# Per-token norm factors in column form (`rcol`) computed on VectorE instead of by TensorE matmuls and PSUM copies, with the waits of the column-turning step adjusted

A Trainium2 kernel in raw Bass, reviewed for correctness before it was run.

## The reference

~~~python
import jax, jax.numpy as jnp
from jax import lax
import numpy as np
D_MODEL = 1024
BATCH = 1
SEQ = 512
DEPTH = 1
N_META = 16
EPS = 1e-6
ROPE_THETA = 10000.0
GLA_HEADS = 4
GLA_DK = 64
GLA_DV = 128
GLA_LOWRANK = 16
GLA_GATE_NORM = 16.0
GLA_CHUNK = 64
DSA_HEADS = 8
DSA_HD = 64
IDX_HEADS = 8
IDX_HD = 64
TOPK_MAX = 256
Q_BLOCK = 128
D_FF = 2816
GLA_WIDTH = GLA_HEADS * GLA_DV
DSA_WIDTH = DSA_HEADS * DSA_HD
MIX_WIDTH = GLA_WIDTH + DSA_WIDTH
IN_SIZES = (GLA_HEADS * GLA_DK, GLA_HEADS * GLA_DK, GLA_WIDTH, GLA_WIDTH, GLA_LOWRANK,
            DSA_WIDTH, DSA_WIDTH, DSA_WIDTH, IDX_HEADS * IDX_HD, IDX_HD, IDX_HEADS)
IN_COLS = sum(IN_SIZES)
kernel_name = "hymba_gla_dsa_macaron"
def rmsnorm(x, g):
    x32 = x.astype(jnp.float32)
    y = x32 * lax.rsqrt(jnp.mean(x32 * x32, axis=-1, keepdims=True) + EPS)
    return (y * g.astype(jnp.float32)).astype(x.dtype)
def swiglu(h, w_gate, w_up, w_down):
    return (jax.nn.silu(h @ w_gate) * (h @ w_up)) @ w_down
def rope_tables(L, dim):
    pos = jnp.arange(L, dtype=jnp.float32)
    inv_freq = 1.0 / (ROPE_THETA ** (jnp.arange(0, dim, 2, dtype=jnp.float32) / dim))
    ang = pos[:, None] * inv_freq[None, :]
    ang = jnp.concatenate([ang, ang], axis=-1)
    return jnp.cos(ang), jnp.sin(ang)
def apply_rope(x, cos, sin):
    half = x.shape[-1] // 2
    rot = jnp.concatenate([-x[..., half:], x[..., :half]], axis=-1)
    c = cos[None, :, None, :].astype(x.dtype)
    s = sin[None, :, None, :].astype(x.dtype)
    return x * c + rot * s
def gla_mixer(q, k, v, r, a_low, w_a2, b_a, head_norm):
    B, L, _ = q.shape
    dt = q.dtype
    f32 = jnp.float32
    q = q.reshape(B, L, GLA_HEADS, GLA_DK).astype(f32) * (GLA_DK ** -0.5)
    k = k.reshape(B, L, GLA_HEADS, GLA_DK).astype(f32)
    v = v.reshape(B, L, GLA_HEADS, GLA_DV).astype(f32)
    g = jax.nn.log_sigmoid((a_low @ w_a2 + b_a).astype(f32)) / GLA_GATE_NORM
    g = g.reshape(B, L, GLA_HEADS, GLA_DK)
    pad = GLA_CHUNK - N_META
    def to_chunks(t):
        t = jnp.pad(t, ((0, 0), (pad, 0), (0, 0), (0, 0)))
        nc = t.shape[1] // GLA_CHUNK
        return t.reshape(B, nc, GLA_CHUNK, GLA_HEADS, t.shape[-1]).transpose(1, 0, 3, 2, 4)
    qc, kc, vc, gc = to_chunks(q), to_chunks(k), to_chunks(v), to_chunks(g)
    causal = jnp.tril(jnp.ones((GLA_CHUNK, GLA_CHUNK), dtype=bool))
    def step(S, inp):
        qb, kb, vb, gb = inp
        b = jnp.cumsum(gb, axis=2)
        o_inter = jnp.einsum('bhcd,bhde->bhce', qb * jnp.exp(b), S)
        diff = b[:, :, :, None, :] - b[:, :, None, :, :]
        decay = jnp.exp(jnp.where(causal[None, None, :, :, None], diff, -jnp.inf))
        A = jnp.einsum('bhid,bhjd,bhijd->bhij', qb, kb, decay)
        o_intra = jnp.einsum('bhij,bhje->bhie', A, vb)
        b_last = b[:, :, -1:, :]
        S_new = jnp.exp(b_last[:, :, 0, :])[..., None] * S + \
            jnp.einsum('bhjd,bhje->bhde', kb * jnp.exp(b_last - b), vb)
        return S_new, o_inter + o_intra
    S0 = jnp.zeros((B, GLA_HEADS, GLA_DK, GLA_DV), f32)
    _, oc = lax.scan(step, S0, (qc, kc, vc, gc))
    o = oc.transpose(1, 0, 3, 2, 4).reshape(B, -1, GLA_HEADS, GLA_DV)[:, pad:]
    o = rmsnorm(o, head_norm)
    o = o.reshape(B, L, GLA_WIDTH) * jax.nn.silu(r.astype(f32))
    return o.astype(dt)
def dsa_mixer(q, k, v, iq, ik, iw, cos, sin, k_sel):
    B, L, _ = q.shape
    f32 = jnp.float32
    q = apply_rope(q.reshape(B, L, DSA_HEADS, DSA_HD), cos, sin)
    k = apply_rope(k.reshape(B, L, DSA_HEADS, DSA_HD), cos, sin)
    v = v.reshape(B, L, DSA_HEADS, DSA_HD)
    iq = apply_rope(iq.reshape(B, L, IDX_HEADS, IDX_HD), cos, sin)
    ik = apply_rope(ik.reshape(B, L, 1, IDX_HD), cos, sin)[:, :, 0]
    iw = iw * (IDX_HEADS ** -0.5)
    n_blk = -(-L // Q_BLOCK)
    Lp = n_blk * Q_BLOCK
    def to_blocks(t):
        t = jnp.pad(t, ((0, 0), (0, Lp - L)) + ((0, 0),) * (t.ndim - 2))
        t = t.reshape((B, n_blk, Q_BLOCK) + t.shape[2:])
        return jnp.moveaxis(t, 1, 0)
    key_pos = jnp.arange(L)
    q_pos = jnp.arange(Lp).reshape(n_blk, Q_BLOCK)
    def block(args):
        qb, iqb, iwb, tq = args
        idx_logits = jnp.einsum('bqhd,bsd->bqhs', iqb, ik) * (IDX_HD ** -0.5)
        score = jnp.einsum('bqh,bqhs->bqs', iwb, jax.nn.relu(idx_logits)).astype(f32)
        visible = key_pos[None, :] <= tq[:, None]
        score = jnp.where(visible[None], score, -jnp.inf)
        _, idx = lax.top_k(score, k_sel)
        ks = jax.vmap(lambda kk, ii: kk[ii])(k, idx)
        vs = jax.vmap(lambda vv, ii: vv[ii])(v, idx)
        logits = jnp.einsum('bqhd,bqkhd->bhqk', qb, ks).astype(f32) * (DSA_HD ** -0.5)
        valid = idx <= tq[None, :, None]
        logits = jnp.where(valid[:, None], logits, -jnp.inf)
        p = jax.nn.softmax(logits, axis=-1).astype(vs.dtype)
        return jnp.einsum('bhqk,bqkhd->bqhd', p, vs)
    out = lax.map(block, (to_blocks(q), to_blocks(iq), to_blocks(iw), q_pos))
    out = jnp.moveaxis(out, 0, 1).reshape(B, Lp, DSA_WIDTH)[:, :L]
    return out
def token_mixing(hn, w_in, gla_w_a2, gla_b_a, gla_head_norm, w_out, cos, sin, k_sel):
    proj = hn @ w_in
    split_points = np.cumsum(IN_SIZES)[:-1].tolist()
    gq, gk, gv, gr, ga, dq, dk, dv, iq, ik, iw = jnp.split(proj, split_points, axis=-1)
    o_gla = gla_mixer(gq, gk, gv, gr, ga, gla_w_a2, gla_b_a, gla_head_norm)
    o_dsa = dsa_mixer(dq, dk, dv, iq, ik, iw, cos, sin, k_sel)
    return jnp.concatenate([o_gla, o_dsa], axis=-1) @ w_out
def setup_inputs(seed: int = 0) -> dict:
    key = jax.random.key(seed)
    ks = jax.random.split(key, 20)
    f32 = jnp.float32
    def w(k, shape, fan_in):
        return jax.random.normal(k, shape, f32) * (fan_in ** -0.5)
    def gain(k, shape):
        return 1.0 + 0.02 * jax.random.normal(k, shape, f32)
    return {
        "x": jax.random.normal(ks[0], (BATCH, SEQ, D_MODEL), f32),
        "meta_tokens": jax.random.normal(ks[1], (N_META, D_MODEL), f32),
        "ffn1_norm": gain(ks[2], (DEPTH, D_MODEL)),
        "ffn1_w_gate": w(ks[3], (DEPTH, D_MODEL, D_FF), D_MODEL),
        "ffn1_w_up": w(ks[4], (DEPTH, D_MODEL, D_FF), D_MODEL),
        "ffn1_w_down": w(ks[5], (DEPTH, D_FF, D_MODEL), D_FF),
        "mix_norm": gain(ks[6], (DEPTH, D_MODEL)),
        "w_in": w(ks[7], (DEPTH, D_MODEL, IN_COLS), D_MODEL),
        "gla_w_a2": w(ks[8], (DEPTH, GLA_LOWRANK, GLA_HEADS * GLA_DK), GLA_LOWRANK),
        "gla_b_a": 0.01 * jax.random.normal(ks[9], (DEPTH, GLA_HEADS * GLA_DK), f32),
        "gla_head_norm": gain(ks[10], (DEPTH, GLA_DV)),
        "w_out": w(ks[11], (DEPTH, MIX_WIDTH, D_MODEL), MIX_WIDTH),
        "ffn2_norm": gain(ks[12], (DEPTH, D_MODEL)),
        "ffn2_w_gate": w(ks[13], (DEPTH, D_MODEL, D_FF), D_MODEL),
        "ffn2_w_up": w(ks[14], (DEPTH, D_MODEL, D_FF), D_MODEL),
        "ffn2_w_down": w(ks[15], (DEPTH, D_FF, D_MODEL), D_FF),
        "final_norm": gain(ks[16], (D_MODEL,)),
    }
def reference(x, meta_tokens, ffn1_norm, ffn1_w_gate, ffn1_w_up, ffn1_w_down, mix_norm, w_in,
              gla_w_a2, gla_b_a, gla_head_norm, w_out, ffn2_norm, ffn2_w_gate, ffn2_w_up,
              ffn2_w_down, final_norm):
    B, S, _ = x.shape
    k_sel = min(TOPK_MAX, S // 4)
    meta = jnp.broadcast_to(meta_tokens[None].astype(x.dtype), (B, N_META, D_MODEL))
    h = jnp.concatenate([meta, x], axis=1)
    L = h.shape[1]
    cos, sin = rope_tables(L, DSA_HD)
    for layer in range(DEPTH):
        h = h + 0.5 * swiglu(rmsnorm(h, ffn1_norm[layer]), ffn1_w_gate[layer], ffn1_w_up[layer], ffn1_w_down[layer])
        h = h + token_mixing(rmsnorm(h, mix_norm[layer]), w_in[layer], gla_w_a2[layer], gla_b_a[layer],
                             gla_head_norm[layer], w_out[layer], cos, sin, k_sel)
        h = h + 0.5 * swiglu(rmsnorm(h, ffn2_norm[layer]), ffn2_w_gate[layer], ffn2_w_up[layer], ffn2_w_down[layer])
    h = rmsnorm(h, final_norm)
    return h[:, N_META:]
_drawn_inputs = setup_inputs
def setup_inputs(seed=0):
    import zlib
    import numpy as np
    out = dict(_drawn_inputs(seed))
    spreads = {}
    factors = {'ffn1_norm': 4.279,
     'mix_norm': 2.689,
     'gla_b_a': 8.0,
     'gla_head_norm': 6.431,
     'ffn2_norm': 7.825,
     'final_norm': 2.857}
    for name, (base, spread) in spreads.items():
        noise = np.random.default_rng([zlib.crc32(name.encode()), seed]).standard_normal(out[name].shape)
        drawn = base * np.exp(spread * noise) if base else spread * noise
        out[name] = __import__('jax').numpy.asarray(drawn.astype(out[name].dtype))
    for name, factor in factors.items():
        out[name] = (out[name] * factor).astype(out[name].dtype)
    return out
~~~

## The kernel before

This version passed the check below.

Parts that the change does not touch are left out, as marked.

~~~python
import math
from contextlib import ExitStack
import concourse.bass as bass
from concourse import mybir
F32 = mybir.dt.float32
F32R = mybir.dt.float32r
U8 = mybir.dt.uint8
ALU = mybir.AluOpType
ACT = mybir.ActivationFunctionType
AX_X = mybir.AxisListType.X
P = 128
D = 1024
KT = D // P
META, SEQ = 16, 512
TOK = META + SEQ
HALF = TOK // 2
D_FF = 2816
FT = D_FF // P
EPS = 1e-6
GLA_HEADS, DK, DV = 4, 64, 128
HD = 64
HEADS = 8
TOPK = min(256, SEQ // 4)
GATE_NORM = 16.0
RING = 4
UNIT = KT * P
ONE = 1
NEG = -1.0e30
TAKEN = -3.0e38
GROUPS = [(0, 8), (8, 8), (16, FT - 16)]
FFN_UNITS = 2 * FT + KT * len(GROUPS)
C_GQK, C_GV, C_GR, C_GA, C_DQK, C_DV, C_IQ, C_IK = 0, 512, 1024, 1536, 1552, 2576, 3088, 3600
N_GA, N_IKW, G_COL = 16, HD + HEADS, 96
M_IQ, M_IKW, M_GV, M_DQK, M_DV, M_GQK, M_GR, MIX_UNITS = 0, 4, 5, 9, 17, 21, 25, 29
N_DQK = 8
U_FFN1 = 0
U_MIX = U_FFN1 + FFN_UNITS
U_OUT = U_MIX + MIX_UNITS
U_FFN2 = U_OUT + KT
U_END = U_FFN2 + FFN_UNITS
KEYS = [(0, TOPK)] + [(TOPK + 100 * i, 100) for i in range((TOK - TOPK) // 100)]
BLK = [(META, TOPK - META)] + KEYS[1:]
SEEN = [s + n for s, n in BLK]
MASK_AT = [sum(SEEN[:b]) for b in range(len(BLK))]
NWIN = SEQ // P
WIN = [(META + P * w, P) for w in range(NWIN)] + [(0, META)]
FEED = [NWIN] + list(range(NWIN - 1))
LEVELS = [1, 2, 4, 8, 16, 32, 64]
NLV = len(LEVELS) + 1
RC_WIN = [0, 1, 2, 3, 9]
RC_BLK = [4, 5, 6, 7, 8]
OUT_HALVES = [(4, 2), (4, 3), (4, 0), (4, 1), (0, 0), (0, 1), (0, 2), (0, 3)]
OUT_BANK = [6, 7, 4, 5, 0, 1, 2, 3]
EARLY_BANK = {4: 6, 5: 7, 6: 4, 7: 5}
# ... lines 55 to 60 left out
Q_PART = [(0, META, SEQ)]
IQ_PART = [(0, TOPK, TOK - TOPK)]
# ... lines 63 to 66 left out
def build(nc, x, meta, ffn1, ffn2, mix_norm, w_in, w_a2, b_a, head_norm, w_out, final_norm,
          cos_t, sin_t, out):
    ctx = ExitStack()
    with ctx:
        def sb(name, shape, dt=F32, scope=ctx):
            return scope.enter_context(nc.sbuf_tensor(name, shape, dt))
        def sem(name):
            return ctx.enter_context(nc.semaphore(name))
        ps = ctx.enter_context(nc.psum_tensor("ps", [P, 8, 512], F32))
# ... lines 76 to 136 left out
        AT = pjb[:, 0:4, :].rearrange("p a n -> p (a n)")
        og = dv[:, 0:NWIN, :]
        nba = small[:, 48:50]
        def at_win(w, t, e):
            c = ((e * NWIN + w) * 2 + t) * P
            return AT[:, c:c + P]
        w_in_slot = [sem(f"w_in_slot{i}") for i in range(RING)]
# ... lines 144 to 147 left out
        const_loaded, mix_loaded = sem("const_loaded"), sem("mix_loaded")
        vecs_turned, vecs_kept = sem("vecs_turned"), sem("vecs_kept")
        c_zero, consts, lv_step = sem("c_zero"), sem("consts"), sem("lv_step")
        x_turned, x_kept = sem("x_turned"), sem("x_kept")
        h_done, sq_done, ss_zero, ss_done = sem("h_done"), sem("sq_done"), sem("ss_zero"), sem("ss_done")
        x_hi, x_lo = sem("x_hi"), sem("x_lo")
        norm_sum, var_done, inv_done, rstd_done = sem("norm_sum"), sem("var_done"), sem("inv_done"), sem("rstd_done")
        gate_scaled, up_scaled, silu_done = sem("gate_scaled"), sem("up_scaled"), sem("silu_done")
        a_prod, a_hi, a_lo = sem("a_prod"), sem("a_hi"), sem("a_lo")
        ikw_loaded = sem("ikw_loaded")
        tables_done, pj_kept = sem("tables_done"), sem("pj_kept")
        iw_scaled, ga_scaled = sem("iw_scaled"), sem("ga_scaled")
        swapped = [sem(f"swapped{i}") for i in range(13)]
        rope_sin, rope_cos, rope_done = sem("rope_sin"), sem("rope_cos"), sem("rope_done")
        iq_his, iq_los, iqs_stacked = sem("iq_his"), sem("iq_los"), sem("iqs_stacked")
        ik_his, ik_los, iks_stacked = sem("ik_his"), sem("ik_los"), sem("iks_stacked")
        v_kept_dve = sem("v_kept_dve")
        tok_turned, tok_kept, v_kept = sem("tok_turned"), sem("tok_kept"), sem("v_kept")
        idx_done, relu_done, acc_done = sem("idx_done"), sem("relu_done"), sem("acc_done")
        top_found, top_taken, mask_done = sem("top_found"), sem("top_taken"), sem("mask_done")
        q_sin, q_cos, q_roped = sem("q_sin"), sem("q_cos"), sem("q_roped")
        z_done, gate_neg, gate_abs, gate_exp, gate_ln, gate_g, gate_cum = (
            sem("z_done"), sem("gate_neg"), sem("gate_abs"), sem("gate_exp"), sem("gate_ln"), sem("gate_g"),
            sem("gate_cum"))
        gqk_scaled, lv_diff, lv_exp, lv_x, lv_mm, at_done = (
            sem("gqk_scaled"), sem("lv_diff"), sem("lv_exp"), sem("lv_x"), sem("lv_mm"), sem("at_done"))
        kd_turned, kd_kept, s_mm, s_new, o_mm = (
            sem("kd_turned"), sem("kd_kept"), sem("s_mm"), sem("s_new"), sem("o_mm"))
        o_sq, o_sum, o_var, o_inv, o_rstd, gr_kept, gr_silu, m_hi, m_lo = (
            sem("o_sq"), sem("o_sum"), sem("o_var"), sem("o_inv"), sem("o_rstd"), sem("gr_kept"),
            sem("gr_silu"), sem("m_hi"), sem("m_lo"))
        gr_turned, gn_kept, o_turned = sem("gr_turned"), sem("gn_kept"), sem("o_turned")
        qk_done, lg_done, exp_done = sem("qk_done"), sem("lg_done"), sem("exp_done")
        p_turned, pt_dve, pt_act = sem("p_turned"), sem("pt_dve"), sem("pt_act")
        pv_done, sum_inv, o_scaled = sem("pv_done"), sem("sum_inv"), sem("o_scaled")
        r_spread, r_kept, tail_done, tail_min = sem("r_spread"), sem("r_kept"), sem("tail_done"), sem("tail_min")
        kd_ready, qe_ready, kd_diff, kd_exp, qe_exp, el_exp = (
# ... lines 185 to 191 left out
        H_FFN = [KT, KT + KT * len(GROUPS) + KT]
        H_OUT = KT + KT * len(GROUPS)
        H_END = H_FFN[1] + KT * len(GROUPS)
        FFNS = [(ffn1, U_FFN1, 0), (ffn2, U_FFN2, 1)]
# ... lines 196 to 211 left out
        def keep_y(eng, half):
            eng.wait_ge(rstd_done, 4)
            for t in range(4):
                eng.wait_ge(y_turned, 4 * half + t + 1)
                src, dst = ps[:, 4 * half + t, :], xin[:, t, 512 * half:512 * half + 512]
                if half:
                    eng.activation(dst, src, ACT.Copy, scale=rout[:, t:t + 1]).then_inc(y_kept_act, 1)
                else:
                    eng.tensor_scalar(dst, src, rout[:, t:t + 1], None, ALU.mult).then_inc(y_kept, 1)
        def swap_r(sp, swap, n):
            sp.wait_ge(pj_kept, 5 + n + 1)
            if n < 4:
                sp.wait_ge(rope_done, 5)
            else:
                sp.wait_ge(q_roped, n - 3)
            c = META if n < 4 else 0
            swap(5 + n, pjb[:, n, c:], sw[:, n % 4, c:])
        V_BANKS = {M_GV: [4, 5, 6, 7, 2], M_DV: [0, 1, 2, 3, 4]}
        INDEX = [(b0 + c, hd) for b0 in (1, 3) for hd in range(HEADS) for c in range(2)]
        def index_pair(n):
            return (2, 3, 1)[n % 3]
        relu_buf = [gb[:, 0, :], gb[:, 1, :], xb[:, 1, :]]
        RC = [(RC_WIN[w], s, n) for w, (s, n) in enumerate(WIN)] + [(RC_BLK[b], s, n) for b, (s, n) in enumerate(KEYS)]
        def lv_ap(ap, g):
            return ap.rearrange("p t (m a b) -> p t m a b", a=2, b=LEVELS[g - 1])
        def lv_x_of(g):
            return (t01 if g == 1 else xb if g % 2 else xa)[:, :, 0:SEQ]
        LV_DVE = 4
        def lv_bank(g):
            return 2 if g % 2 else 0
        kdt = pjb[:, 4:6, :].rearrange("p t n -> p (t n)")[:, 0:len(FEED) * 2 * P].rearrange(
            "p (j t n) -> p j t n", j=len(FEED), t=2)
        N_KD = META + (NWIN - 1) * P
        kdx = mask[:, MASK_AT[-1] + SEEN[-1] - 2 * N_KD:].rearrange("p (t n) -> p t n", t=2)
        S = mask[:, 0:NWIN * 2 * DV].rearrange("p (w t n) -> p w t n", w=NWIN, t=2)
        qe = ikga[:, :, 0:SEQ]
        gq_on, gk_on, gb_on = gq[:, :, META:TOK], gk[:, :, META:TOK], gb[:, :, META:TOK]
        o_square = [xa[:, 0, 0:SEQ], xa[:, 1, 0:SEQ]]
        o_ssq = small[:, 16:32].rearrange("p (w g) -> p w g", w=NWIN)
        o_r = small[:, 32:48].rearrange("p (w g) -> p w g", w=NWIN)
        def o_psum(w):
            return ps[:, 2 * (w % 2):2 * (w % 2) + 2, 0:2 * DV]
        def tokens(w):
            return slice(WIN[w][0], WIN[w][0] + P)
        def pe_mixer(pe, product, product_k, norm_product):
            for m in range(5):
# ... lines 258 to 282 left out
            def out_mm(n, k, dd, c):
# ... lines 284 to 289 left out
                return pe.matmul(ps[:, bank, :], ww[:, slot, k * 256 + dd * P:k * 256 + (dd + 1) * P],
                                 rr[:, tile, META:TOK], start=(starts and k == 0 and c == 0),
                                 stop=((early or k0 == 0) and k == 3 and c == 2))
            def out_step(n, k):
# ... lines 294 to 299 left out
                    if n >= 4 and k == 3 and dd == 0:
                        mm.then_inc(out_even, 1)
                if k == 3:
                    mm.then_inc(w_used, 1)
            def out_tiles(n):
                pe.wait_ge(w_split, H_OUT_U[n] + RING + 1)
                for dd in range(2):
                    for k in range(4):
                        for c in range(3):
                            mm = out_mm(n, k, dd, c)
                    if dd == 0:
                        mm.then_inc(out_even, 1)
                mm.then_inc(w_used, 1)
            pe.wait_ge(pj_kept, 4)
            v_unit(M_GV, 0, WIN)
            def turn_columns():
                pe.wait_ge(pj_kept, 5)
                pe.wait_ge(iw_scaled, 1)
                pe.wait_ge(ga_scaled, 1)
                pe.wait_ge(rstd_done, 2)
                for c, s, n in RC:
                    pe.matmul(ps[0:n, 3, c:c + 1], rstd[0:1, s:s + n], ones[0:1, 0:1], start=True, stop=True)
                for b in range(1, len(BLK)):
                    s, n = BLK[b]
                    mm = pe.transpose(ps[0:n, 1, 8 * b:8 * b + 8], ga[64:64 + HEADS, s:s + n],
                                      ident[64:64 + HEADS, 64:64 + HEADS])
                mm.then_inc(tok_turned, 1)
            v_unit(M_GV, 1, WIN, turn_columns)
            for q in range(2, 4):
                v_unit(M_GV, q, WIN)
            pe.wait_ge(iq_his, 8)
            pe.wait_ge(iqs_stacked, 8 * 16)
            pe.wait_ge(iks_stacked, 2 * 16)
            def dqk_step(k):
                u = U_MIX + M_DQK
                if k == 0:
                    pe.wait_ge(w_split, u + RING + 1)
                    pe.wait_ge(tok_kept, 4)
                mm = product_k(u % RING, 0, P, xh, xl, k, KT, k, 1, Q_PART)
                if k == KT - 1:
                    mm.then_inc(w_used, 1)
            for n, (b, hd) in enumerate(INDEX):
                q = index_pair(n)
                if n == 0:
                    pe.wait_ge(v_kept, 1)
                elif n == 1:
                    pe.wait_ge(v_kept_dve, 1)
                elif n == 2:
                    pe.wait_ge(v_kept_dve, 3)
                    pe.wait_ge(tok_kept, 4)
                else:
                    if n == 3:
                        pe.wait_ge(v_kept, 2)
                    pe.wait_ge(relu_done, n - 2)
                s, w = BLK[b]
                for a, (k0, kn) in enumerate(key_parts(b)):
                    kn = max(kn, 256)
                    for part in range(2):
                        mm = pe.matmul(ps[0:w, 2 * q + a, 0:kn], iqs[:, hd, s:s + w], iks[:, part, k0:k0 + kn],
                                       start=(part == 0), stop=(part == 1))
                mm.then_inc(idx_done, 1)
                if n % 4 == 3:
                    dqk_step(n // 4)
            for t in range(2):
                q = 2 + t
                pe.wait_ge(relu_done, 31 + t)
                for a in range(2):
                    mm = pe.matmul(ps[:, 2 * q + a, 0:HALF], wa2[:, t, :], ga[0:N_GA, a * HALF:(a + 1) * HALF],
                                   start=True, stop=True)
                mm.then_inc(z_done, 1)
            for r in range(1, N_DQK):
# ... lines 371 to 380 left out
            FILL_BANK = [0, 1, 0, 0, 0, 1]
# ... lines 382 to 393 left out
            def logits(p):
                for n in (2 * p, 2 * p + 1):
                    b, hd, s, w = att_step(n)
                    pair, e = hd // 2, HD * (hd % 2)
                    pe.matmul(ps[0:w, qk_bank(n), 0:main_keys(b)], pjb[e:e + HD, pair, s:s + w],
                              pjb[e:e + HD, 4 + pair, 0:main_keys(b)], start=True, stop=True).then_inc(qk_done, 1)
            def tails(e):
                b, _, s, w = att_step(0)
# ... lines 402 to 484 left out
            def turn_kd(c):
                if c == 0:
                    pe.wait_ge(kd_ready, 1)
                    pe.wait_ge(r_kept, len(BLK))
                for j in (2 * c, 2 * c + 1):
                    s, n = WIN[FEED[j]]
# ... lines 491 to 504 left out
            def turn_gates(pair):
                if pair == 0:
                    pe.wait_ge(s_new, 1 + 2 * (NWIN - 1))
                else:
                    pe.wait_ge(gn_kept, 2)
# ... lines 510 to 514 left out
            def level(g):
                if g == 0:
                    pe.wait_ge(gqk_scaled, 4)
                    pe.wait_ge(gr_kept, 2)
                    pe.wait_ge(o_scaled, len(BLK))
                else:
                    pe.wait_ge(lv_x, 2 * g)
# ... lines 522 to 606 left out
            for n in range(4, 8):
                if n == 4:
                    pe.wait_ge(g_lo, NWIN)
                out_tiles(n)
        H_OUT_U = [U_OUT + n for n in range(len(OUT_HALVES))]
# ... lines 612 to 618 left out
        ATT_ORDER = [4, 3, 2, 1, 0]
        N_ATT = HEADS * len(BLK)
# ... lines 621 to 627 left out
        PAIRS = N_ATT // 2
        TAIL_BANK, TAIL = 3, TOK - 512
# ... lines 630 to 633 left out
        TURNS = []
# ... lines 635 to 639 left out
        FILL_UNITS = [M_GQK, M_GQK + 1, M_GQK + 2, M_GQK + 3, M_GR, M_GR + 1]
# ... lines 641 to 655 left out
        def keep_probs(eng, n):
            b, hd, s, w = att_step(n)
            t = TURNS.index((True, n))
            eng.wait_ge(p_turned, n + 1)
            if n >= 3:
                eng.wait_ge(pv_done, n - 2)
            src, dst = ps[:, 4 + t % 2, 0:(b + 1) * w], pt[:, n % 3, 0:(b + 1) * w]
            if by_dve(n):
                eng.tensor_copy(dst, src).then_inc(pt_dve, 1)
            else:
                eng.activation(dst, src, ACT.Copy).then_inc(pt_act, 1)
        def act_mixer(act, hi, prep_hi, root):
            def keep_part(bank, dst, u, parts):
                ((_, t, n),) = parts
                act.wait_ge(w_used, u + RING + 1)
                act.activation(dst[:, t:t + n], ps[:, bank, 0:n], ACT.Copy).then_inc(pj_kept, 1)
            def keep(bank, dst, rows, u, i=None):
                act.wait_ge(w_used, at(i, 4, u + RING + 1))
                act.activation(halves(dst), ps[0:rows, bank:bank + 2, 0:HALF], ACT.Copy).then_inc(pj_kept, 1)
            def keep_v(dst, m0, blocks, cols, first):
                act.wait_ge(w_used, U_MIX + m0 + 3 + RING + 1)
                act.wait_ge(tok_kept, 4)
                for b, (s, n) in enumerate(blocks[0:first]):
                    src, to = ps[0:n, V_BANKS[m0][b], :], dst[0:n, b]
                    act.activation(to, src, ACT.Copy, scale=rcol[0:n, cols[b]:cols[b] + 1]).then_inc(v_kept, 1)
            for m in range(5):
                hi(U_MIX + m + 2)
                if m == 1:
                    root(1)
                if m < 4:
                    keep_part(2 * m, iq[:, m, :], U_MIX + m, IQ_PART)
                elif m == 4:
                    keep(0, ik[0:HD, :], HD, U_MIX + m)
            for m in range(4):
                act.wait_ge(rope_done, m + 1)
                for e in range(2):
                    rows = slice(HD * e, HD * (e + 1))
                    act.activation(iqs[rows, 2 * m + e, TOPK:TOK], iq[rows, m, TOPK:TOK], ACT.Copy).then_inc(iq_his, 1)
            hi(U_MIX + M_GV + 2)
            act.wait_ge(rope_done, 5)
            act.activation(iks[0:HD, 0, :], ik[0:HD, :], ACT.Copy).then_inc(ik_his, 1)
            for q in range(1, 4):
                hi(U_MIX + M_GV + q + 2)
            keep_v(gv[:, :, :], M_GV, WIN, RC_WIN, 2)
            for n, (b, hd) in enumerate(INDEX):
                w = BLK[b][1]
                act.wait_ge(idx_done, n + 1)
# ... lines 703 to 761 left out
            for p in range(PAIRS):
                for n in (2 * p, 2 * p + 1):
# ... lines 764 to 769 left out
                    if n == 22:
                        act.wait_ge(gate_cum, 2 * len(WIN))
                        act.activation(qe, gb_on, ACT.Exp, scale=-1.0 / GATE_NORM).then_inc(qe_exp, 1)
                    if n == 26:
# ... lines 774 to 798 left out
            def kd_keep(c):
                act.wait_ge(kd_turned, c + 1)
                for j in (2 * c, 2 * c + 1):
# ... lines 802 to 804 left out
                    act.activation(kdt[0:n, j:j + cnt, :, :].rearrange("p j t n -> p (j t n)"),
                                   ps[0:n, 4 + c, 2 * P * (j % 2):2 * P * (j % 2 + cnt)], ACT.Copy).then_inc(kd_kept, 1)
            def keep_gates(pair):
                act.wait_ge(gr_turned, pair + 1)
# ... lines 809 to 828 left out
            for part in gr:
                act.activation(part[:, :, META:TOK], part[:, :, META:TOK], ACT.Silu).then_inc(gr_silu, 1)
            level_take(7)
            hi(U_OUT + 4)
# ... lines 833 to 856 left out
            root_o(3)
            gla_hi(2)
            hi(U_OUT + 6)
            gla_hi(3)
            hi(U_OUT + 7)
            for d in range(KT):
                if d in (1, 3):
                    hi(U_OUT + 8 + d // 2)
                prep_hi(2, d, H_OUT + d)
                if d >= 2:
                    act.wait_ge(ss_done, 2 * KT + d - 1)
                act.activation(t01[:, d % 2, META:TOK], h[:, d, META:TOK], ACT.Square).then_inc(sq2_done, 1)
        def dve_mixer(dve, prep, prep_lo):
            dve.wait_ge(rstd_done, 2)
            dve.wait_ge(mix_loaded, 48)
            dve.tensor_tensor(cosr, cosr, rstd[:, :], ALU.mult).then_inc(tables_done, 1)
            dve.tensor_tensor(sinr, sinr, rstd[:, :], ALU.mult).then_inc(tables_done, 1)
            dve.wait_ge(tables_done, 2)
            def rope(n, x, s, rows, c):
                dve.wait_ge(swapped[n], 64 if rows == P else 32)
                dve.tensor_tensor(s[0:rows, c:], s[0:rows, c:], sinr[0:rows, c:], ALU.mult).then_inc(rope_sin, 1)
                dve.tensor_tensor(x[0:rows, c:], x[0:rows, c:], cosr[0:rows, c:], ALU.mult).then_inc(rope_cos, 1)
                dve.wait_ge(rope_sin, n + 1)
                dve.wait_ge(rope_cos, n + 1)
                dve.tensor_tensor(x[0:rows, c:], x[0:rows, c:], s[0:rows, c:], ALU.add).then_inc(rope_done, 1)
            dve.tensor_scalar(nba, ba, -1.0, None, ALU.mult).then_inc(nba_done, 1)
            for m in range(4):
                rope(m, iq[:, m, :], sw[:, m, :], P, TOPK)
            dve.wait_ge(w_used, U_MIX + M_IKW + RING + 1)
            dve.scalar_tensor_tensor(out=halves(ga[64:64 + HEADS, :]), in0=ps[64:64 + HEADS, 0:2, 0:HALF],
                                     scalar=HEADS ** -0.5 * HD ** -0.5, in1=halves(rstd[64:64 + HEADS, :]),
                                     op0=ALU.mult, op1=ALU.mult).then_inc(iw_scaled, 1)
            dve.tensor_tensor(halves(ga[0:N_GA, :]), ps[G_COL:G_COL + N_GA, 0:2, 0:HALF],
                              halves(rstd[G_COL:G_COL + N_GA, :]),
                              ALU.mult).then_inc(ga_scaled, 1)
            rope(4, ik, sw[:, 0, :], HD, 0)
            dve.wait_ge(tok_turned, 1)
            dve.tensor_copy(rcol[:, 0:5], ps[:, 3, 0:5]).then_inc(tok_kept, 1)
            dve.tensor_copy(rcol[0:100, 5:9], ps[0:100, 3, 5:9]).then_inc(tok_kept, 1)
            dve.tensor_copy(rcol[0:WIN[-1][1], 9:10], ps[0:WIN[-1][1], 3, 9:10]).then_inc(tok_kept, 1)
            dve.tensor_copy(iwt[0:100, :], ps[0:100, 1, 8:40]).then_inc(tok_kept, 1)
            dve.wait_ge(tok_kept, 4)
            dve.wait_ge(consts, 3)
            dve.wait_ge(ik_his, 1)
            dve.tensor_tensor(iks[0:HD, 1, :], ik[0:HD, :], iks[0:HD, 0, :].bitcast(F32),
                              ALU.subtract).then_inc(ik_los, 1)
            for hd in range(HEADS):
                m, e = divmod(hd, 2)
                rows = slice(HD * e, HD * (e + 1))
                dve.wait_ge(iq_his, hd + 1)
                dve.tensor_tensor(iq_lo[rows, m, TOPK:TOK], iq[rows, m, TOPK:TOK],
                                  iqs[rows, hd, TOPK:TOK].bitcast(F32), ALU.subtract).then_inc(iq_los, 1)
            dve.wait_ge(w_used, U_MIX + M_GV + 3 + RING + 1)
            for b in range(2, len(WIN)):
                n = WIN[b][1]
                dve.tensor_scalar(gv[0:n, b, :], ps[0:n, V_BANKS[M_GV][b], :], rcol[0:n, RC_WIN[b]:RC_WIN[b] + 1], None,
                                  ALU.mult).then_inc(v_kept_dve, 1)
            for n, (b, hd) in enumerate(INDEX):
                w = BLK[b][1]
                sc = mask[0:w, MASK_AT[b]:MASK_AT[b] + SEEN[b]]
                weight = iwt[0:w, 8 * (b - 1) + hd:8 * (b - 1) + hd + 1]
# ... lines 918 to 921 left out
                else:
                    dve.wait_ge(acc_done, n - 1)
                    dve.scalar_tensor_tensor(out=sc, in0=r, scalar=weight, in1=sc, op0=ALU.mult,
                                             op1=ALU.add).then_inc(acc_done, 1)
            dve.wait_ge(acc_done, 32)
            for b in range(len(BLK)):
                s, w = BLK[b]
                own = mask[0:w, MASK_AT[b] + s:MASK_AT[b] + s + w]
                if b == 0:
                    dve.memset(mask[0:w, MASK_AT[0]:MASK_AT[0] + META], 0.0).then_inc(tri_done, 1)
                    dve.tensor_copy(own, tri[0:w, 0:w]).then_inc(mask_done, 1)
                else:
                    dve.tensor_tensor(own, own, tri[0:w, 0:w], ALU.add).then_inc(tri_done, 1)
            dve.wait_ge(tri_done, 5)
            rounds = TOPK // 8
# ... lines 937 to 960 left out
            dve.wait_ge(mask_done, 5)
            dve.wait_ge(lv_step, 5 * len(LEVELS))
            def masked(n):
                b, hd, s, w = att_step(n)
# ... lines 965 to 1010 left out
            def gate_work(n):
                if n == 1:
                    dve.wait_ge(gate_ln, 1)
                    dve.wait_ge(gate_neg, 2)
                    dve.tensor_tensor(t01[:, :, :], t01[:, :, :], gb[:, :, :], ALU.add).then_inc(gate_g, 1)
                elif 2 <= n < 2 + 2 * len(WIN):
                    t, (s, w) = (n - 2) // len(WIN), WIN[(n - 2) % len(WIN)]
                    dve.wait_ge(gate_g, 1)
                    dve.tensor_tensor_scan(gb[:, t, s:s + w], ones[:, 0:w], t01[:, t, s:s + w], 0.0, ALU.mult,
                                           ALU.add).then_inc(gate_cum, 1)
                elif n in (12, 14):
                    dve.wait_ge(gate_cum, 2 * len(WIN))
                    level_diff(1, n // 14)
                elif n == 18:
# ... lines 1025 to 1101 left out
            def states():
# ... lines 1103 to 1105 left out
                for w in range(1, NWIN):
                    dve.wait_ge(s_new, 2 * w - 1)
                    for t in range(2):
                        c = (2 * (w % 2) + t) * P
                        col = t * (NWIN - 1) + w - 1
                        dve.scalar_tensor_tensor(out=S[:, w, t, :], in0=S[:, w - 1, t, :], scalar=elast[:, col:col + 1],
                                                 in1=ps[:, 4 + w // 2, c:c + DV], op0=ALU.mult,
                                                 op1=ALU.add).then_inc(s_new, 1)
            level_take(0)
            for g in range(2, NLV):
# ... lines 1116 to 1128 left out
            def add_early(d):
                dve.wait_ge(w_used, U_OUT + (d - 4) // 2 + RING + 1)
                part = h[:, d, META:TOK]
                dve.tensor_tensor(part, ps[:, EARLY_BANK[d], :], part, ALU.add).then_inc(h_early, 1)
            def mean_square(w):
                dve.wait_ge(o_sq, w + 1)
                dve.tensor_reduce(o_ssq[:, w, :], o_square[w % 2].rearrange("p (g n) -> p g n", n=DV), AX_X,
                                  ALU.add).then_inc(o_sum, 1)
                dve.wait_ge(o_sum, w + 1)
                dve.tensor_scalar(o_r[:, w, :], o_ssq[:, w, :], 1.0 / DV, EPS, ALU.mult, ALU.add).then_inc(o_var, 1)
                dve.wait_ge(o_var, w + 1)
                dve.reciprocal(o_r[:, w, :], o_r[:, w, :]).then_inc(o_inv, 1)
# ... lines 1141 to 1172 left out
            def add_out(d):
# ... lines 1174 to 1179 left out
                part = h[:, d, META:TOK]
                dve.tensor_tensor(part, ps[:, OUT_BANK[d], :], part, ALU.add).then_inc(h_done, 1)
            def add_square(d):
                dve.wait_ge(sq2_done, d + 1)
                dve.wait_ge(ss_done, 2 * KT + d)
                dve.tensor_tensor(ss[:, META:TOK], ss[:, META:TOK], t01[:, d % 2, META:TOK], ALU.add).then_inc(ss_done, 1)
            add_out(0)
            for d in range(KT):
# ... lines 1188 to 1196 left out
        def _(sp):
# ... lines 1198 to 1206 left out
            load_x(1)
            sp.dma_start(xin[0:META, 4, :], meta).then_inc(x_loaded[4], 16)
            for n, g in enumerate([ffn1[0], mix_norm, ffn2[0], final_norm]):
                sp.dma_start(vec_rows[KT * n:KT * (n + 1), :], g.rearrange("(k p) -> k p", p=P)).then_inc(const_loaded, 16)
# ... lines 1211 to 1276 left out
            for hd in range(HEADS):
                m, e = divmod(hd, 2)
                sp.wait_ge(iq_los, hd + 1)
                sp.dma_start(iqs[HD * (1 - e):HD * (2 - e), hd, TOPK:TOK].bitcast(F32),
                             iq_lo[HD * e:HD * (e + 1), m, TOPK:TOK].bitcast(F32)).then_inc(iqs_stacked, 16)
            for m in range(11, MIX_UNITS):
                load_mix(m)
# ... lines 1284 to 1296 left out
        def _(pool):
            pool.sem_inc(w_split, RING)
            pool.memset(ident[:, :], 0.0).then_inc(c_zero, 1)
            pool.memset(ones[:, :], 1.0).then_inc(consts, 1)
            pool.wait_ge(c_zero, 1)
            pool.affine_select(out=ident[:, :], in_=ident[:, :], compare_op=ALU.not_equal, fill=1.0, base=0,
                               pattern=[[-1, P]], channel_multiplier=1).then_inc(consts, 1)
            def lo(u, i=None):
                slot = u % RING
# ... lines 1306 to 1318 left out
            pool.affine_select(out=tri[:, :], in_=tri[:, :], compare_op=ALU.is_ge, fill=NEG, base=0,
                               pattern=[[-1, P]], channel_multiplier=1).then_inc(consts, 1)
            steps = 0
            for n, s in enumerate(LEVELS):
# ... lines 1323 to 1325 left out
                if n:
                    pool.wait_ge(lv_step, steps)
                pool.memset(scratch, 0.0).then_inc(lv_step, 1)
                steps += 1
                pool.wait_ge(lv_step, steps)
                pool.memset(blk[:, :, 1, :], 1.0).then_inc(lv_step, 1)
                steps += 1
                pool.wait_ge(lv_step, steps)
                pool.affine_select(out=blk[:, :, 1, :], in_=blk[:, :, 1, :], compare_op=ALU.is_ge, fill=0.0,
                                   base=0, pattern=[[-2 * s, P // (2 * s)], [0, s]],
                                   channel_multiplier=1).then_inc(lv_step, 1)
                steps += 1
                pool.wait_ge(lv_step, steps)
                pool.affine_select(out=blk[:, :, 1, :], in_=blk[:, :, 1, :], compare_op=ALU.is_ge, fill=0.0,
                                   base=s - 1, pattern=[[2 * s, P // (2 * s)], [0, s]],
                                   channel_multiplier=-1).then_inc(lv_step, 1)
                steps += 1
                pool.wait_ge(lv_step, steps)
                pool.tensor_copy(lvm[:, n, :], scratch).then_inc(lv_step, 1)
                steps += 1
            run(1 + len(LEVELS), U_MIX + 6 - 1 - len(LEVELS))
# ... lines 1347 to 1350 left out
            for n in range(8):
# ... lines 1352 to 1358 left out
                pool.wait_ge(q_cos, n + 1)
                pool.tensor_tensor(r, r, s, ALU.add).then_inc(q_roped, 1)
            lo(U_MIX + M_DV + 3)
            lo(U_MIX + M_GQK)
# ... lines 1363 to 1372 left out
        def _(act):
# ... lines 1374 to 1386 left out
            def root(norm):
                act.wait_ge(inv_done, norm + 1)
                part = rstd[:, tokens_of(norm)]
                act.activation(part, part, ACT.Sqrt).then_inc(rstd_done, 1)
            def ffn(u0, number, norm):
                u = u0
# ... lines 1393 to 1443 left out
            act.wait_ge(inv_done, 4)
            act.activation(rout, rout, ACT.Sqrt).then_inc(rstd_done, 1)
            keep_y(act, 1)
        @block.vector
        def _(dve):
# ... lines 1449 to 1453 left out
            def prep(norm, d, h_count):
# ... lines 1455 to 1465 left out
                dve.wait_ge(ss_zero, norm + 1)
                dve.tensor_tensor(ss[:, tk], ss[:, tk], t1[:, tk], ALU.add).then_inc(ss_done, 1)
            def prep_lo(norm, d):
                n = norm * KT + d
# ... lines 1470 to 1474 left out
            def invert(norm):
                dve.wait_ge(norm_sum, norm + 1)
                part = rstd[:, tokens_of(norm)]
                dve.tensor_scalar(as_parts(part, norm), psum_parts(6, norm), 1.0 / D, EPS, ALU.mult,
                                  ALU.add).then_inc(var_done, 1)
                dve.wait_ge(var_done, norm + 1)
                dve.reciprocal(part, part).then_inc(inv_done, 1)
            def ffn(u0, number, norm):
                u = u0
                hd = H_FFN[number]
                ft = number * FT
                tk = tokens_of(norm)
                dve.wait_ge(rstd_done, norm + 1)
                for f0, cnt in GROUPS:
                    with dve.Fori(0, cnt // 2) as i:
                        for j in range(2):
                            F = ft + f0 + j
# ... lines 1492 to 1498 left out
                            dve.tensor_tensor(as_parts(t1[:, tk], norm), psum_parts(bank + 2, norm),
                                              as_parts(rstd[:, tk], norm), ALU.mult).then_inc(up_scaled, 1)
                            dve.wait_ge(silu_done, at(i, 2, F + 1))
                            dve.wait_ge(up_scaled, at(i, 2, F + 3))
# ... lines 1503 to 1510 left out
                    for d in range(KT):
# ... lines 1512 to 1514 left out
                        dve.scalar_tensor_tensor(out=as_parts(h[:, d, tk], norm), in0=psum_parts(bank, norm), scalar=0.5,
                                                 in1=as_parts(h[:, d, tk], norm), op0=ALU.mult, op1=ALU.add).then_inc(h_done, 1)
                        if last:
                            prep(norm + 1, d, hd + d)
# ... lines 1519 to 1534 left out
            for d in range(KT):
                dve.wait_ge(sq0_done, d + 1)
                dve.wait_ge(ss_zero, 1)
                if d:
                    dve.wait_ge(ss_done, d)
                dve.tensor_tensor(ss[:, :], ss[:, :], t01[:, 1 - d % 2, :], ALU.add).then_inc(ss_done, 1)
            dve.sem_inc(sq_done, KT)
            invert(0)
# ... lines 1543 to 1547 left out
            dve.wait_ge(norm_sum, 4)
            dve.tensor_scalar(rout, ps[:, 7, 0:4], 1.0 / D, EPS, ALU.mult, ALU.add).then_inc(var_done, 1)
            dve.wait_ge(var_done, 4)
            dve.reciprocal(rout, rout).then_inc(inv_done, 1)
            keep_y(dve, 0)
        @block.tensor
        def _(pe):
# ... lines 1555 to 1576 left out
            def ffn(u0, number, norm):
# ... lines 1578 to 1581 left out
                for f0, cnt in GROUPS:
# ... lines 1583 to 1603 left out
                    F = ft + f0
                    def a_ready(k):
                        pe.wait_ge(a_lo, ONE + F + k + 1)
                    with pe.Fori(0, KT // 4) as i:
                        for j in range(4):
                            pe.wait_ge(up_scaled, F + cnt + (1 if j == 0 else 2))
                            pe.wait_ge(h_done, at(i, 4, hd + j - 3))
                            product(u + j, 2 * j, P, ah, al, cnt, i, a_ready if j == 0 else None, norm=norm)
                    u += KT
                    hd += KT
            pe.wait_ge(consts, 2)
            for n in range(10):
                t, half = n // 2, n % 2
                w = x_cols(n)[1]
                if n == 4:
                    pe.wait_ge(const_loaded, 96)
                    pe.transpose(ps[:, 7, 0:4 * KT + 3], vec_rows[:, :],
                                 ident[0:4 * KT + 3, 0:4 * KT + 3]).then_inc(vecs_turned, 1)
                if n == 7:
                    pe.wait_ge(vecs_kept, 1)
# ... lines 1624 to 1650 left out
INPUTS = ["x", "meta_tokens", "ffn1_norm", "ffn1_w_gate", "ffn1_w_up", "ffn1_w_down", "mix_norm", "w_in", "gla_w_a2",
# ... lines 1652 to 1659 left out
def kernel(**inputs):
# ... lines 1661 to 1667 left out
    for name, v in given.items():
# ... lines 1669 to 1671 left out
        a[name] = nc.dram_tensor(f"in_{name}", v.shape, F32, kind="ExternalInput").ap()
    out = nc.dram_tensor("out_0", (SEQ, D), F32, kind="ExternalOutput").ap()
# ... lines 1674 to 1681 left out
~~~

## The change

The mixer needs the reciprocal RMS of each token as a per-partition column in `rcol`, to scale the V projections. `rstd` already holds the same row on every partition, so VectorE multiplies it by the identity and reduces along the free axis, which picks the diagonal directly. This replaces ten tiny matmuls into PSUM bank 3 and three PSUM copies. The work moves to the start of the VectorE mixer, and `turn_columns` is left with only the transposes of the index weights.

~~~diff
--- before.py
+++ after.py
@@ -162,8 +162,9 @@
         iq_his, iq_los, iqs_stacked = sem("iq_his"), sem("iq_los"), sem("iqs_stacked")
         ik_his, ik_los, iks_stacked = sem("ik_his"), sem("ik_los"), sem("iks_stacked")
         v_kept_dve = sem("v_kept_dve")
         tok_turned, tok_kept, v_kept = sem("tok_turned"), sem("tok_kept"), sem("v_kept")
+        rcol_prod, rcol_done = sem("rcol_prod"), sem("rcol_done")
         idx_done, relu_done, acc_done = sem("idx_done"), sem("relu_done"), sem("acc_done")
         top_found, top_taken, mask_done = sem("top_found"), sem("top_taken"), sem("mask_done")
         q_sin, q_cos, q_roped = sem("q_sin"), sem("q_cos"), sem("q_roped")
         z_done, gate_neg, gate_abs, gate_exp, gate_ln, gate_g, gate_cum = (
@@ -230,9 +231,8 @@
         INDEX = [(b0 + c, hd) for b0 in (1, 3) for hd in range(HEADS) for c in range(2)]
         def index_pair(n):
             return (2, 3, 1)[n % 3]
         relu_buf = [gb[:, 0, :], gb[:, 1, :], xb[:, 1, :]]
-        RC = [(RC_WIN[w], s, n) for w, (s, n) in enumerate(WIN)] + [(RC_BLK[b], s, n) for b, (s, n) in enumerate(KEYS)]
         def lv_ap(ap, g):
             return ap.rearrange("p t (m a b) -> p t m a b", a=2, b=LEVELS[g - 1])
         def lv_x_of(g):
             return (t01 if g == 1 else xb if g % 2 else xa)[:, :, 0:SEQ]
@@ -314,12 +314,8 @@
             v_unit(M_GV, 0, WIN)
             def turn_columns():
                 pe.wait_ge(pj_kept, 5)
                 pe.wait_ge(iw_scaled, 1)
-                pe.wait_ge(ga_scaled, 1)
-                pe.wait_ge(rstd_done, 2)
-                for c, s, n in RC:
-                    pe.matmul(ps[0:n, 3, c:c + 1], rstd[0:1, s:s + n], ones[0:1, 0:1], start=True, stop=True)
                 for b in range(1, len(BLK)):
                     s, n = BLK[b]
                     mm = pe.transpose(ps[0:n, 1, 8 * b:8 * b + 8], ga[64:64 + HEADS, s:s + n],
                                       ident[64:64 + HEADS, 64:64 + HEADS])
@@ -333,9 +329,9 @@
             def dqk_step(k):
                 u = U_MIX + M_DQK
                 if k == 0:
                     pe.wait_ge(w_split, u + RING + 1)
-                    pe.wait_ge(tok_kept, 4)
+                    pe.wait_ge(tok_kept, 1)
                 mm = product_k(u % RING, 0, P, xh, xl, k, KT, k, 1, Q_PART)
                 if k == KT - 1:
                     mm.then_inc(w_used, 1)
             for n, (b, hd) in enumerate(INDEX):
@@ -345,9 +341,9 @@
                 elif n == 1:
                     pe.wait_ge(v_kept_dve, 1)
                 elif n == 2:
                     pe.wait_ge(v_kept_dve, 3)
-                    pe.wait_ge(tok_kept, 4)
+                    pe.wait_ge(tok_kept, 1)
                 else:
                     if n == 3:
                         pe.wait_ge(v_kept, 2)
                     pe.wait_ge(relu_done, n - 2)
@@ -673,9 +669,9 @@
                 act.wait_ge(w_used, at(i, 4, u + RING + 1))
                 act.activation(halves(dst), ps[0:rows, bank:bank + 2, 0:HALF], ACT.Copy).then_inc(pj_kept, 1)
             def keep_v(dst, m0, blocks, cols, first):
                 act.wait_ge(w_used, U_MIX + m0 + 3 + RING + 1)
-                act.wait_ge(tok_kept, 4)
+                act.wait_ge(rcol_done, 4)
                 for b, (s, n) in enumerate(blocks[0:first]):
                     src, to = ps[0:n, V_BANKS[m0][b], :], dst[0:n, b]
                     act.activation(to, src, ACT.Copy, scale=rcol[0:n, cols[b]:cols[b] + 1]).then_inc(v_kept, 1)
             for m in range(5):
@@ -871,8 +867,20 @@
             dve.wait_ge(mix_loaded, 48)
             dve.tensor_tensor(cosr, cosr, rstd[:, :], ALU.mult).then_inc(tables_done, 1)
             dve.tensor_tensor(sinr, sinr, rstd[:, :], ALU.mult).then_inc(tables_done, 1)
             dve.wait_ge(tables_done, 2)
+            dve.wait_ge(consts, 3)
+            dve.wait_ge(lv_step, 5 * len(LEVELS))
+            at_c = 0
+            for n_done, (c0, s, n, cnt) in enumerate(((0, META, P, NWIN), (4, 0, TOPK, 1), (5, TOPK, 100, 4),
+                                                      (9, 0, META, 1))):
+                part = xb[0:n, :, :].rearrange("p t n -> p (t n)")[:, at_c:at_c + cnt * n].rearrange(
+                    "p (c n) -> p c n", n=n)
+                dve.tensor_tensor(part, rstd[0:n, s:s + cnt * n].rearrange("p (c n) -> p c n", n=n),
+                                  ident[0:n, 0:n].unsqueeze(1).broadcast_to([n, cnt, n]), ALU.mult).then_inc(rcol_prod, 1)
+                dve.wait_ge(rcol_prod, n_done + 1)
+                dve.tensor_reduce(rcol[0:n, c0:c0 + cnt], part, AX_X, ALU.add).then_inc(rcol_done, 1)
+                at_c += cnt * n
             def rope(n, x, s, rows, c):
                 dve.wait_ge(swapped[n], 64 if rows == P else 32)
                 dve.tensor_tensor(s[0:rows, c:], s[0:rows, c:], sinr[0:rows, c:], ALU.mult).then_inc(rope_sin, 1)
                 dve.tensor_tensor(x[0:rows, c:], x[0:rows, c:], cosr[0:rows, c:], ALU.mult).then_inc(rope_cos, 1)
@@ -890,14 +898,11 @@
                               halves(rstd[G_COL:G_COL + N_GA, :]),
                               ALU.mult).then_inc(ga_scaled, 1)
             rope(4, ik, sw[:, 0, :], HD, 0)
             dve.wait_ge(tok_turned, 1)
-            dve.tensor_copy(rcol[:, 0:5], ps[:, 3, 0:5]).then_inc(tok_kept, 1)
-            dve.tensor_copy(rcol[0:100, 5:9], ps[0:100, 3, 5:9]).then_inc(tok_kept, 1)
-            dve.tensor_copy(rcol[0:WIN[-1][1], 9:10], ps[0:WIN[-1][1], 3, 9:10]).then_inc(tok_kept, 1)
             dve.tensor_copy(iwt[0:100, :], ps[0:100, 1, 8:40]).then_inc(tok_kept, 1)
-            dve.wait_ge(tok_kept, 4)
-            dve.wait_ge(consts, 3)
+            dve.wait_ge(tok_kept, 1)
+            dve.wait_ge(rcol_done, 4)
             dve.wait_ge(ik_his, 1)
             dve.tensor_tensor(iks[0:HD, 1, :], ik[0:HD, :], iks[0:HD, 0, :].bitcast(F32),
                               ALU.subtract).then_inc(ik_los, 1)
             for hd in range(HEADS):
~~~

## The check

The check is the build for the chip, then a run in the instruction-level simulator with its race detector on. The run must end, and the outputs must be finite and agree with the reference within bounds. The ways it can end:

A. it passes
B. a data race: two accesses to the same memory (SBUF, PSUM or DRAM) that nothing orders, a PSUM bank conflict among them
C. a semaphore race: a wait that different increments can meet, or an increment or clear that is not ordered with a wait and can change what the wait sees
D. deadlock or hang: instructions wait on each other for ever, whether the build finds the cycle, the simulator stops, or the run times out
E. NaN or inf turns up in an output or on the way
F. wrong values: finite, but they differ from the reference by more than the check allows
G. a read of memory that was never written or still holds another tile's data, or an access out of bounds
H. the build refuses the kernel: no space, an operand or instruction that the hardware rules do not allow, or a check of the builder such as low-precision accumulation
I. the chip stops the program with an error

## The review, before the run

**Waits dropped from `turn_columns`.** This place deserves the least trust. The four index-weight transposes remain:

`pe.transpose(ps[0:n, 1, 8 * b:8 * b + 8], ga[64:64 + HEADS, s:s + n], ...)`

Each has n = 100, so together they write partitions 0–99 of bank 1, columns 8–39. Before that, banks 0 and 1 hold the `M_IKW` product, which has three readers:
- ScalarE's `keep(0, ik[0:HD, :], ...)` reads partitions 0–63. It is covered by `pe.wait_ge(pj_kept, 5)`.
- VectorE's `scalar_tensor_tensor` reads `ps[64:64 + HEADS, 0:2, 0:HALF]`. It is covered by `pe.wait_ge(iw_scaled, 1)`.
- VectorE's next instruction reads `ps[G_COL:G_COL + N_GA, 0:2, 0:HALF]`, which is partitions 96–111 and columns 0–263 of both banks. It signals `ga_scaled`, and its wait has been removed.

The overlap is in bytes as well as in the bank: partitions 96–99, columns 8–39 of bank 1. The removed matmuls wrote bank 3, so the `ga_scaled` wait was not theirs. It protected this read.

**Can another chain order the two?**
- `iw_scaled` is raised by the VectorE instruction before the `ga` read, so it says nothing about that read.
- `rope_done` 5 does follow `ga_scaled` on VectorE. ScalarE waits for it only after `hi(U_MIX + M_GV + 2)`.
- `turn_columns` runs inside `v_unit(M_GV, 1, ...)`, unit `U_MIX + 6`. Its `hi` is issued at m = 4 of ScalarE's first loop, before `pj_kept` reaches 5. That `hi` cannot depend on `rope_done` 5, because rope 4 needs `swapped[4]`, which needs `pj_kept` 5.
- GV banks are 4, 5, 6, 7 and 2, so reuse of those banks brings in no wait on the `ga` read.
- The body of `v_unit` and the Pool split of unit 6 are not shown. Neither has a visible reason to wait on `ga_scaled`.

TensorE may therefore overwrite part of the gate's low-rank rows while VectorE is still reading them. It also shares bank 1, quadrant 3 with that read. The Trainium skill's PSUM page requires engines to be kept apart by bank and quadrant.

**Later uses of `ga` and the banks.** The z matmuls read `ga[0:N_GA]` only after INDEX, and `pe.wait_ge(v_kept_dve, 1)` already places that after `ga_scaled`. `dqk_step` writes bank 0 after `tok_kept` 1, which is also after it. Only the transposes are exposed.

**Scratch in `xb`.** Used columns are 4·128 + 128 + 4·100 + 16 = 1056 = 2·528, an exact fit with disjoint regions. The added `lv_step` wait is 5·7 = 35, the Pool's full count, and should cover Pool's level-mask scratch. ScalarE's later writes to `relu_buf[2]` follow its `rcol_done` 4 wait. Safe.

**Indices.** Columns 0–3 are the windows from META, 4 is (0, 128), 5–8 are the 100-token blocks from 128, and 9 is (0, 16). These match the old `RC`. `rstd` is used elementwise on all partitions, so diagonal selection is valid.

**Counts.** `rcol_prod` rises once per trip and is waited at 1 to 4 before each reduction. `rcol_done` ends at 4, and both `keep_v` and VectorE wait for 4. `tok_kept` now ends at 1, and every wait shown is lowered to 1. Safe in the shown code.

**Deadlock.** The new VectorE waits depend on Pool work interleaved with early FFN1 units. No cycle is visible.

**Build rules and numerics.** Both SBUF inputs start at partition 0, and the reduction has the 3-D-to-2-D form already used by `mean_square`. Adding zeros to one value is exact. Safe.

Chances: A 9%, B 83%, C 1%, D 2%, E 0.5%, F 1.5%, G 1%, H 1.5%, I 0.5%.

Forecast: B

## The result

The version failed with a data race.

~~~text
PsumBankConflict: PSUM bank conflict (core 0): PE WRITE(ps) and the earlier DVE READ(ps) both use PSUM bank 1, partitions 96-127, and nothing orders them: the earlier instruction is DVE instruction #212 and engine PE is only synchronized with DVE instructions through #211. Two engines may not access one 2048-byte PSUM bank within the same 32-partition quadrant at the same time, reads included and whether or not their bytes overlap (here partitions 96-111 on DVE and 0-99 on PE): the bank is one single-ported RAM per partition and the hardware does not arbitrate. On trn2 the NEFF runs to completion and NRT reports TRAINIUM_NC_ERROR_TYPE_PSUM_COLLISION (NRT_EXEC_COMPLETED_WITH_ERR, code 1004), a colliding read can return corrupted data and a colliding Activation or DVE write is mostly dropped; measured for every pairing of a PE write, an Activation read or write and a DVE read or write in one block, clean across quadrants and across banks. Order the two with a semaphore wait, or put them on different banks. (neuron-cc's scheduler fences such pairs, in a pass concourse does not run; Tile serializes the accesses to each PSUM bank.)
Prior Instruction I-2608 : DVE TensorTensor out=[dt.float32@ikga_set+528:[[1056, 16], [1, 528]]] in=[dt.float32@ps_set+393216:[[4096, 16], [512, 2], [1, 264]], dt.float32@rstd_set+50688:[[528, 16], [1, 528]]] op=AluOpType.mult  update:S[ga_scaled]++1
Current Instruction I-5584 :  PE Matmult wait:S[iw_scaled]>=1 out=[dt.float32@ps_set+520:[[4096, 100], [1, 8]]] in=[dt.float32@ident_set+8256:[[128, 8], [1, 8]], dt.float32@ikga_set+68240:[[1056, 8], [1, 100]]] start_tensor_calc=True stop_tensor_calc=True is_transpose=True tile_size=(32, 128) tile_position=(64, 0) 
~~~

## The repair

A later version passed the same check. Against the failing version:

~~~diff
--- before.py
+++ after.py
@@ -309,18 +309,19 @@
                             mm = out_mm(n, k, dd, c)
                     if dd == 0:
                         mm.then_inc(out_even, 1)
                 mm.then_inc(w_used, 1)
             pe.wait_ge(pj_kept, 4)
             v_unit(M_GV, 0, WIN)
             def turn_columns():
                 pe.wait_ge(pj_kept, 5)
                 pe.wait_ge(iw_scaled, 1)
+                pe.wait_ge(ga_scaled, 1)
                 for b in range(1, len(BLK)):
                     s, n = BLK[b]
                     mm = pe.transpose(ps[0:n, 1, 8 * b:8 * b + 8], ga[64:64 + HEADS, s:s + n],
                                       ident[64:64 + HEADS, 64:64 + HEADS])
                 mm.then_inc(tok_turned, 1)
             v_unit(M_GV, 1, WIN, turn_columns)
             for q in range(2, 4):
                 v_unit(M_GV, q, WIN)
             pe.wait_ge(iq_his, 8)
~~~

## Why

**The fault.** The change takes two waits out of `turn_columns`, along with the ten small matmuls that turned `rstd` into columns. One of them, `pe.wait_ge(ga_scaled, 1)`, protected something the change keeps: the index-weight transposes into PSUM bank 1.

Bank 1 still holds the second half of the `M_IKW` product when the transposes start. VectorE reads it twice, in this order:
- The `scalar_tensor_tensor` on `ps[64:64 + HEADS, 0:2, 0:HALF]` signals `iw_scaled`.
- The next instruction, `dve.tensor_tensor(halves(ga[0:N_GA, :]), ps[G_COL:G_COL + N_GA, 0:2, 0:HALF], ...)`, signals `ga_scaled`.

After the change `turn_columns` waits for `pj_kept` 5 and `iw_scaled` 1 only. `pj_kept` 5 covers ScalarE's copy of partitions 0–63. `iw_scaled` 1 covers the first VectorE read and says nothing of the second.

**The tool's numbers.**
- The VectorE input starts at 393216 = 96 · 4096, with 16 partitions and `[512, 2], [1, 264]`. That is partitions 96–111 of banks 0 and 1.
- The TensorE output starts at 520 = 512 + 8, with 100 partitions and 8 columns. That is bank 1, columns 8–15.
- Its `ga` operand starts at 68240 = 64 · 1056 + 528 + 128. That is row 64, token 128, so this is the transpose for b = 1, the first of the four.

The shared quadrant is partitions 96–127. The message puts the unordered read at VectorE instruction #212 and says TensorE is synchronized through #211 only. This fits `iw_scaled` being raised by the instruction directly before the `ga` read, and the printed `wait:S[iw_scaled]>=1` on the TensorE instruction agrees. It also shows that no omitted part of `v_unit` supplies another ordering.

The overlap is one of bytes as well as of quadrant. The four transposes write columns 8–39 of bank 1 on partitions 0–99, and the read takes columns 0–263 on partitions 96–111. The common part is partitions 96–99, columns 8–39. These are the first four low-rank gate rows for tokens 272–303.

**The repair.** One line puts `pe.wait_ge(ga_scaled, 1)` back before the transposes. `ga_scaled` is raised by the reading instruction itself, so reaching 1 means that the read has completed. TensorE passes the wait once, before the first transpose, so all four are covered. This is a cure: it orders the two accesses and does not merely hide them from the checker.

The other removed wait, `pe.wait_ge(rstd_done, 2)`, stays out. The deleted matmuls read `rstd`; the transposes read only `ga` and `ident`. The new `rcol` arithmetic, the `xb` scratch, `rcol_done` and the lowered `tok_kept` counts are the same in the failing and the passing version. They have nothing to do with the fault.

**Not settled.** The failing run stopped at the conflict, so it does not show whether its output values would have been wrong. It also does not show how close in time the two accesses would fall on silicon.

## On a chip

Yes, it could do harm: the Trainium skill's PSUM page says that two engines on one bank and quadrant at the same time raise `PSUM_COLLISION` (status 1004), and that colliding reads return wrong data. By the code, a transpose that landed before the read would also overwrite gate inputs on partitions 96–99 with no error. Whether the timing would bring either about on a chip is not run.

## The review in hindsight

The review forecast B and named the pair of instructions that the tool reported. The deciding step was to list all three readers of the `M_IKW` product in banks 0 and 1 and to match each with a remaining wait. The third, `ps[G_COL:G_COL + N_GA, 0:2, 0:HALF]`, had none.

Two further steps made it firm. The review noted that the removed matmuls wrote bank 3, so the `ga_scaled` wait had never been theirs. It then looked for another chain, through `rope_done` 5 and the `hi` of unit `U_MIX + 6`, and found that it could not order the two.

It left open that the omitted body of `v_unit` might hold such a wait, which the tool's "only synchronized with DVE instructions through #211" closed. The lines it called safe (the `xb` scratch, the `rcol` columns, the `rcol_done` and `tok_kept` counts) are unchanged in the version that passed.

## What to carry to other kernels

When instructions are removed, check each wait that goes with them against what stays: a wait placed before a group may guard only the part that is kept. For every PSUM bank that a remaining instruction writes, list all earlier readers by bank and 32-partition quadrant and find the wait that covers each one. A semaphore raised by one instruction does not cover the instruction after it on the same engine, even when both read the same bank.
